# A change to a kernel

A Trainium2 kernel in raw Bass for eight cores. Each change is traced through the code before it is run; then its result is given, and at the end why.

## The inputs

From the reference program:

~~~python
D_MODEL = 1024
BATCH = 8
SEQ = 2048
DEPTH = 2
N_META = 16
BLOCK = 128
META_PAD = BLOCK - N_META
HEAD_DIM = 64
ROPE_THETA = 10000.0
NORM_EPS = 1e-6
NEG_INF = -1e30
SWA_HEADS = D_MODEL // (2 * HEAD_DIM)
SWA_KV_HEADS = SWA_HEADS // 4
SWA_GROUP = SWA_HEADS // SWA_KV_HEADS
SWA_WINDOW = 128
SWA_WIDTH = SWA_HEADS * HEAD_DIM
SWA_KV_WIDTH = SWA_KV_HEADS * HEAD_DIM
CONV_CHANNELS = D_MODEL // 2
CONV_WIDTH = 31
CONV_LN_EPS = 1e-5
SB_HEADS = D_MODEL // HEAD_DIM
SB_WIDTH = SB_HEADS * HEAD_DIM
AB_SPLITS = (SWA_WIDTH, SWA_KV_WIDTH, SWA_KV_WIDTH, SWA_WIDTH, 2 * CONV_CHANNELS, CONV_CHANNELS)
AB_IN = sum(AB_SPLITS)
AB_MIX = SWA_WIDTH + CONV_CHANNELS
SB_SPLITS = (SB_WIDTH, SB_WIDTH, SB_WIDTH, SB_WIDTH)
SB_IN = sum(SB_SPLITS)
N_EVEN = (DEPTH + 1) // 2
N_ODD = DEPTH // 2
def setup_inputs(seed: int = 0) -> dict:
    key = jax.random.key(seed)
    ks = jax.random.split(key, 16)
    f32 = jnp.float32
    nrm = lambda k, s: jax.random.normal(k, s, dtype=f32)
    return {
        "x": nrm(ks[0], (BATCH, SEQ, D_MODEL)),
        "meta_tokens": nrm(ks[1], (N_META, D_MODEL)),
        "ab_pre_norm": 1.0 + 0.05 * nrm(ks[2], (N_EVEN, D_MODEL)),
        "ab_w_in": nrm(ks[3], (N_EVEN, D_MODEL, AB_IN)) * D_MODEL ** -0.5,
        "ab_sinks": nrm(ks[4], (N_EVEN, SWA_HEADS)),
        "ab_conv_w": nrm(ks[5], (N_EVEN, CONV_WIDTH, CONV_CHANNELS)) * CONV_WIDTH ** -0.5,
        "ab_conv_b": 0.02 * nrm(ks[6], (N_EVEN, CONV_CHANNELS)),
        "ab_conv_ln_g": 1.0 + 0.05 * nrm(ks[7], (N_EVEN, CONV_CHANNELS)),
        "ab_conv_ln_b": 0.02 * nrm(ks[8], (N_EVEN, CONV_CHANNELS)),
        "ab_w_pw2": nrm(ks[9], (N_EVEN, CONV_CHANNELS, CONV_CHANNELS)) * CONV_CHANNELS ** -0.5,
        "ab_w_out": nrm(ks[10], (N_EVEN, AB_MIX, D_MODEL)) * AB_MIX ** -0.5,
        "ab_post_norm": 1.0 + 0.05 * nrm(ks[11], (N_EVEN, D_MODEL)),
        "sb_pre_norm": 1.0 + 0.05 * nrm(ks[12], (N_ODD, D_MODEL)),
        "sb_w_in": nrm(ks[13], (N_ODD, D_MODEL, SB_IN)) * D_MODEL ** -0.5,
        "sb_w_out": nrm(ks[14], (N_ODD, SB_WIDTH, D_MODEL)) * SB_WIDTH ** -0.5,
        "sb_post_norm": 1.0 + 0.05 * nrm(ks[15], (N_ODD, D_MODEL)),
    }
~~~

## The kernel

This version passes the check below. Parts that the changes do not touch are left out, as marked.

~~~python
import numpy as np
from contextlib import ExitStack
import concourse.bass as bass
import concourse.mybir as mybir
from concourse.bass_utils import run_bass_kernel_spmd
F32 = mybir.dt.float32
BF16 = mybir.dt.bfloat16
AF = mybir.ActivationFunctionType
ALU = mybir.AluOpType
D = 1024
T = 2176
NB = 17
PAD = 112
SEQ = 2048
NEG = -240000.0
NEG_SB = -30000.0
W0C = 27 * 128
NT = 256
EPS = 1e-6
# ... lines 20 to 36 stand in the diff
NROWS = 1024 + 8
class Engine:
    def __init__(self, e):
        self.e = e
        self.seen = {}
    def wait_ge(self, sem, value):
        if value > self.seen.get(sem.name, 0):
            self.seen[sem.name] = value
            self.e.wait_ge(sem, value)
class Arena:
# ... lines 47 to 50 left out
    def f32(self, n):
        assert self.off + n <= self.n, ('SBUF arena overflow', self.off, n, self.n)
        a = self.ap[:, self.off:self.off + n]
        self.off += n
        return a
    def bf16(self, n):
        w = (n + 1) // 2
        return self.f32(w).bitcast(BF16)
    def mark(self):
        return self.off
    def reset(self, m):
        self.off = m
CHUNKS = [(b0, min(2, NB - b0)) for b0 in range(0, NB, 2)]
# ... lines 64 to 81 stand in the diff
    w0_d = dt('w0', [D, W0C])
    wpw2_d = dt('wpw2', [512, 512])
    wout0_d = dt('wout0', [D, D])
    w1_d = dt('w1', [8, D, 512])
    wout1_d = dt('wout1', [D, D])
    vecs_d = dt('vecs', [128, NVEC])
    rows_d = dt('rows', [128, NROW])
    cst_d = dt('cst', [128, NCD])
# ... lines 90 to 96 stand in the diff
        def sem(name):
            return st.enter_context(nc.semaphore(name))
        def bank(i):
            return ps[:, i * 512:(i + 1) * 512]
        def bankbf(i):
            return ps[:, i * 512:(i + 1) * 512].bitcast(BF16)
        h = A.f32(NB * D).rearrange('p (b d) -> p b d', b=NB)
        cst = A.bf16(NCB)
        vecs = A.f32(NVEC)
        rows = A.f32(NROWS)
        stat = A.f32(3 * 2 * NB)
# ... lines 108 to 111 left out
        ident = cst[:, K_ID:K_ID + 128]
        tri = cst[:, K_TRI:K_TRI + 128]
        comp = cst[:, K_COMP:K_COMP + 128]
# ... lines 115 to 134 left out
        pT = [A.bf16(512) for _ in range(3)]
# ... lines 136 to 138 left out
        ptmp = A.f32(512)
        sig = ropeA
        cs = A.f32(2 * NT).rearrange('p (k n) -> p k n', k=2)
# ... lines 142 to 164 stand in the diff
        d_cst, d_cstm, d_vecs, d_sink, d_rows = sem('d_cst'), sem('d_cstm'), sem('d_vecs'), sem('d_sink'), sem('d_rows')
        d_h = [sem('d_h%d' % b) for b in range(NB)]
        d_w0, d_wpw2, d_wout0, d_cs, d_w1, d_wout1, d_out = (sem('d_w0'), sem('d_wpw2'), sem('d_wout0'), sem('d_cs'),
                                                             sem('d_w1'), sem('d_wout1'), sem('d_out'))
        s_h0, s_ones, s_halo, s_esink = sem('s_h0'), sem('s_ones'), sem('s_halo'), sem('s_esink')
        s_nact, s_rs, s_xs, s_xT, s_xn = sem('s_nact'), sem('s_rs'), sem('s_xs'), sem('s_xT'), sem('s_xn')
        s_rot = sem('s_rot')
        s_rope, s_radd = sem('s_rope'), sem('s_radd')
        s_ga, s_v, s_sig, s_u, s_gb = sem('s_ga'), sem('s_v'), sem('s_sig'), sem('s_u'), sem('s_gb')
        s_sc, s_p, s_av, s_den, s_atok = sem('s_sc'), sem('s_p'), sem('s_av'), sem('s_den'), sem('s_atok')
        s_aT, s_mixa = sem('s_aT'), sem('s_mixa')
        s_dg, s_cv, s_acc, s_y, s_stat = sem('s_dg'), sem('s_cv'), sem('s_acc'), sem('s_y'), sem('s_stat')
        s_mean, s_var, s_rstd, s_z, s_cact, s_mixc = (sem('s_mean'), sem('s_var'), sem('s_rstd'), sem('s_z'),
                                                      sem('s_cact'), sem('s_mixc'))
# ... lines 179 to 187 stand in the diff
            e.dma_start(out=rows[:, RS_SINK:RS_SINK + 8], in_=rows_d[:, R_SINK:R_SINK + 8]).then_inc(d_sink, 16)
            sp_.wait_ge(s_h0, 1)
            e.dma_start(out=h[PAD:128, 0, :], in_=meta_d).then_inc(d_h[0], 16)
            for b in range(1, NB):
                e.dma_start(out=h[:, b, :], in_=x_d[(b - 1) * 128:b * 128, :]).then_inc(d_h[b], 16)
            e.dma_start(out=rows[:, 0:1024], in_=rows_d[:, R_GPOST0:R_GPOST0 + 1024]).then_inc(d_rows, 16)
            for ch, (b0, nb) in enumerate(CHUNKS):
                sp_.wait_ge(s_rope, 5 * ch)
                e.dma_start(out=cs[:, :, 0:nb * 128], in_=rope3[:, :, b0 * 128:(b0 + nb) * 128]).then_inc(d_cs, 16)
            sp_.wait_ge(s_oe, 2 * NB)
            e.dma_start(out=rows[:, 0:1024], in_=rows_d[:, R_GPOST1:R_GPOST1 + 1024]).then_inc(d_rows, 16)
            for b in range(1, NB):
                sp_.wait_ge(s_hadd, 2 * NB + 2 * b)
                e.dma_start(out=out_d[(b - 1) * 128:b * 128, :], in_=h[:, b, :]).then_inc(d_out, 16)
            sp_.wait_ge(d_out, 16 * (NB - 1))
# ... lines 203 to 209 stand in the diff
                e.dma_start(out=wpw2[:, kc, :], in_=wpw2_d[kc * 128:(kc + 1) * 128, :]).then_inc(d_wpw2, 16)
            for kc in range(8):
                e.dma_start(out=wout0[:, kc, :], in_=wout0_d[kc * 128:(kc + 1) * 128, :]).then_inc(d_wout0, 16)
            e.memset(ubuf[:, :, 0:30], 0.0).then_inc(s_halo, 4)
            e.memset(vext[:, :, :, 64:66], 1.0).then_inc(s_ones, 1)
            for ch, (b0, nb) in enumerate(CHUNKS):
                t0, nt = b0 * 128, nb * 128
                for i in range(5):
                    po.wait_ge(s_rope, 5 * ch + i + 1)
                    if i < 4:
                        po.wait_ge(s_sc, SC0[b0])
                        e.tensor_tensor(out=qT[:, i, 0:nt], in0=ropeA[:, 0:nt], in1=ropeB[:, 0:nt],
                                        op=ALU.add).then_inc(s_radd, 1)
                    else:
                        e.tensor_tensor(out=kT[:, t0:t0 + nt], in0=ropeA[:, 0:nt], in1=ropeB[:, 0:nt],
                                        op=ALU.add).then_inc(s_radd, 1)
                for i in range(4):
                    po.wait_ge(s_cv, 8 * (4 * ch + 4))
                    po.wait_ge(s_u, 4 * ch + i + 1)
                    e.tensor_copy(out=ubuf[:, i, 0:30], in_=ubuf[:, i, nt:nt + 30]).then_inc(s_halo, 1)
                for b in range(b0, b0 + nb):
                    for half in range(2):
                        po.wait_ge(s_oe, 2 * b + half + 1)
# ... lines 233 to 246 stand in the diff
                    hs = h[:, b, half * 512:(half + 1) * 512]
                    e.tensor_tensor(out=hs, in0=hs, in1=ptmp1[:, 0:512], op=ALU.add).then_inc(s_hadd, 1)
        def pe_program(e):
# ... lines 250 to 256 left out
            def norm_transposes(n, src, uses0):
                pe.wait_ge(s_xs, n + 1)
                pe.wait_ge(uses0[0], uses0[1])
                for kc in range(8):
                    m = e.transpose(out=bankbf(0)[:, kc * 128:(kc + 1) * 128], in_=src[:, kc * 128:(kc + 1) * 128], identity=ident)
                m.then_inc(s_xT, 1)
# ... lines 263 to 265 left out
            for ch, (b0, nb) in enumerate(CHUNKS):
                nt = nb * 128
# ... lines 268 to 274 left out
                for i in range(5):
                    bk = rotate()
# ... lines 277 to 280 left out
                for i in range(0, 4, 2):
                    bk = rotate()
# ... lines 283 to 285 left out
                for bi in range(nb):
                    bk = rotate()
# ... lines 288 to 292 left out
                def side_job(k):
                    bk = rotate()
# ... lines 295 to 298 left out
                    else:
                        i = 2 * (k - 4)
                        proj(bk, 0, C_GB + i)
                        proj(bk, 256, C_GB + i + 1).then_inc(s_rot, 1)
                        freed.append((s_gb, 4 * ch + i + 2))
                side = 0
                for bi in range(nb):
                    n = b0 + bi
                    kbs = [n] + ([n - 1] if n >= 2 else []) + ([0] if n >= 1 else [])
                    mcols = [K_MCUR0 if n == 0 else K_MCUR] + ([K_MPREV] if n >= 2 else []) + ([K_MMETA] if n >= 1 else [])
                    for g in range(2):
                        rhs_q = qT[g * 64:(g + 1) * 64, :, bi * 128:(bi + 1) * 128]
                        pe.wait_ge(s_radd, 5 * (ch + 1))
                        pe.wait_ge(d_cstm, 16)
                        sc = SC0[n] + g * len(kbs)
                        for ti, kb in enumerate(kbs):
                            pe.wait_ge(s_p, sc)
                            if bi == 0 and g == 0:
# ... lines 317 to 323 stand in the diff
                            if side < 6:
                                side_job(side)
                                side += 1
                        ob = bank(7)[:, 0:260].rearrange('p (i d) -> p i d', i=4)
# ... lines 328 to 331 left out
                        for i in range(4):
                            for ti, kb in enumerate(kbs):
                                m = e.matmul(out=ob[:, i, :], lhsT=pT[ti][:, i * 128:(i + 1) * 128], rhs=vext[:, kb, g, 0:65],
# ... lines 335 to 337 left out
                    pe.wait_ge(s_xn, b0 + nb)
# ... lines 339 to 345 left out
                for i in range(4):
                    bk = rotate()
# ... lines 348 to 369 left out
                for oc in range(4):
                    bk = rotate()
# ... lines 372 to 384 left out
                for bi in range(nb):
                    for half in range(2):
                        for c in range(8):
                            m = e.matmul(out=bank([(5, 6), (4, 7)][bi][half]), lhsT=mixT[:, c, bi * 128:(bi + 1) * 128],
                                         rhs=wout0[:, c, half * 512:(half + 1) * 512], start=c == 0, stop=c == 7)
# ... lines 390 to 496 stand in the diff
                        m = e.matmul(out=bank(u % 4), lhsT=mixT1[:, c, (b - 1) * 128:b * 128],
                                     rhs=wout1[:, c, half * 512:(half + 1) * 512], start=c == 0, stop=c == 7)
                    m.then_inc(s_op, 1)
        def act_program(e):
            ac = Engine(e)
            def norm_stats(n, src, junk_, d):
                sq, lg, rs = stat[:, n:n + 1], stat[:, 34 + n:35 + n], stat[:, 68 + n:69 + n]
                ac.wait_ge(d[0], d[1])
                e.activation(out=junk_, in_=src, func=AF.Square, accum_out=sq).then_inc(s_nact, 1)
                ac.wait_ge(s_nact, 2 * n + 1)
                e.activation(out=lg, in_=sq, func=AF.Ln, scale=1.0 / D, bias=EPS).then_inc(s_nact, 1)
                ac.wait_ge(s_nact, 2 * n + 2)
                e.activation(out=rs, in_=lg, func=AF.Exp, scale=-0.5).then_inc(s_rs, 1)
            def out_stats(n, banks, junk_):
                for half in range(2):
                    ac.wait_ge(s_op, 2 * n + half + 1)
# ... lines 513 to 522 left out
            for ch, (b0, nb) in enumerate(CHUNKS):
                nt = nb * 128
# ... lines 525 to 536 left out
                def side_job(k):
                    bk = [1, 2, 3][(ROT0[ch] + 7 + nb + k) % 3]
# ... lines 539 to 564 left out
                for i in range(4):
# ... lines 566 to 568 left out
                    bk = [1, 2, 3][(ROT0[ch] + 13 + nb + i) % 3]
                    ac.wait_ge(s_cv, 8 * (4 * ch + i + 1))
                    e.activation(out=acc[:, i, 0:nt], in_=bank(bk)[:, 0:nt], func=AF.Identity,
                                 bias=vecs[:, V_CB + i:V_CB + i + 1]).then_inc(s_acc, 1)
                    ac.wait_ge(s_acc, 4 * ch + i + 1)
                    ac.wait_ge(s_stat, 4 * ch)
                    e.activation(out=ybf[:, i, 0:nt], in_=acc[:, i, 0:nt], func=AF.Copy).then_inc(s_y, 1)
                    e.activation(out=ysq[:, i, 0:nt], in_=acc[:, i, 0:nt], func=AF.Square).then_inc(s_y, 1)
                ac.wait_ge(s_stat, 4 * ch + 4)
                ac.wait_ge(s_z, 4 * ch)
                e.activation(out=mean_sb[:, 0:nt], in_=bank(4)[:, 0:nt], func=AF.Copy).then_inc(s_mean, 1)
                ac.wait_ge(s_var, ch + 1)
                e.activation(out=var_sb[:, 0:nt], in_=var_sb[:, 0:nt], func=AF.Ln, bias=1e-5).then_inc(s_lnv, 1)
                ac.wait_ge(s_lnv, ch + 1)
                e.activation(out=var_sb[:, 0:nt], in_=var_sb[:, 0:nt], func=AF.Exp, scale=-0.5).then_inc(s_rstd, 1)
                for i in range(4):
                    ac.wait_ge(s_z, 4 * ch + i + 1)
                    ac.wait_ge(s_mixc, 4 * ch)
                    e.activation(out=cact[:, i, 0:nt], in_=acc[:, i, 0:nt], func=AF.Silu, scale=vecs[:, V_LNG + i:V_LNG + i + 1],
                                 bias=vecs[:, V_LNB + i:V_LNB + i + 1]).then_inc(s_cact, 1)
                for bi in range(nb):
                    out_stats(b0 + bi, [(5, 6), (4, 7)][bi], junk)
# ... lines 591 to 629 stand in the diff
            dv = Engine(e)
            def scale_block(n, src, dst):
                dv.wait_ge(s_rs, n + 1)
                dv.wait_ge(s_xT, n)
                e.tensor_scalar(out=dst, in0=src, scalar1=stat[:, 68 + n:69 + n], scalar2=None, op0=ALU.mult).then_inc(s_xs, 1)
            def gain_block(n, gcol, dst):
                dv.wait_ge(s_xT, n + 1)
                dv.wait_ge(d_vecs, 16)
                e.tensor_tensor(out=dst, in0=bankbf(0).rearrange('p (k n) -> p k n', k=8),
                                in1=vecs[:, gcol:gcol + 8].unsqueeze(2).to_broadcast([128, 8, 128]), op=ALU.mult).then_inc(s_xn, 1)
            def out_block(n, b, banks, ptmp_):
                dv.wait_ge(s_osq, 2 * n + 2)
                e.tensor_tensor(out=osum[:, n:n + 1], in0=ostat[:, 2 * n:2 * n + 1], in1=ostat[:, 2 * n + 1:2 * n + 2],
                                op=ALU.add).then_inc(s_oss, 1)
                dv.wait_ge(s_orstd, n + 1)
                dv.wait_ge(d_rows, 16 if n < NB else 32)
# ... lines 646 to 653 left out
            for ch, (b0, nb) in enumerate(CHUNKS):
                nt = nb * 128
# ... lines 656 to 699 left out
                for i in range(4):
# ... lines 701 to 705 left out
                    for q in range(8):
# ... lines 707 to 712 left out
                        e.tensor_tensor(out=dg_all[:, (grp % 2) * 512:(grp % 2) * 512 + kk * 128].rearrange('p (k m) -> p k m', k=kk),
                                        in0=ident.unsqueeze(1).to_broadcast([128, kk, 128]),
                                        in1=vecs[:, w:w + kk].unsqueeze(2).to_broadcast([128, kk, 128]), op=ALU.mult).then_inc(s_dg, 1)
                dv.wait_ge(s_mean, ch + 1)
                e.tensor_tensor(out=var_sb[:, 0:nt], in0=mean_sb[:, 0:nt], in1=mean_sb[:, 0:nt], op=ALU.mult).then_inc(s_msq, 1)
                dv.wait_ge(s_msq, ch + 1)
                e.tensor_tensor(out=var_sb[:, 0:nt], in0=bank(5)[:, 0:nt], in1=var_sb[:, 0:nt], op=ALU.subtract).then_inc(s_var, 1)
                for i in range(4):
                    dv.wait_ge(s_y, 8 * ch + 8)
                    e.tensor_tensor(out=acc[:, i, 0:nt], in0=acc[:, i, 0:nt], in1=mean_sb[:, 0:nt], op=ALU.subtract).then_inc(s_zc, 1)
                    dv.wait_ge(s_zc, 4 * ch + i + 1)
                    dv.wait_ge(s_rstd, ch + 1)
                    e.tensor_tensor(out=acc[:, i, 0:nt], in0=acc[:, i, 0:nt], in1=var_sb[:, 0:nt], op=ALU.mult).then_inc(s_z, 1)
                for oc in range(4):
                    dv.wait_ge(s_rot, r0 + 13 + nb + oc + 1)
                    dv.wait_ge(s_gb, 4 * ch + oc + 1)
                    e.tensor_tensor(out=mixT[:, 4 + oc, 0:nt], in0=rbank(17 + nb + oc)[:, 0:nt], in1=gbT[:, oc, 0:nt],
                                    op=ALU.mult).then_inc(s_mixc, 1)
# ... lines 731 to 781 stand in the diff
            block.tensor(pe_program)
            block.scalar(act_program)
            block.vector(dve_program)
# ... lines 785 to 787 left out
def _consts():
    c = np.zeros((128, NCD), np.float32)
    K_SBM, K_MCUR, K_MPREV, K_MMETA, K_MCUR0 = D_L1M, D_L0M, D_L0M + 512, D_L0M + 1024, D_L0M + 1536
    r = np.arange(128)
    c[:, K_ID:K_ID + 128] = np.eye(128, dtype=np.float32)
# ... lines 793 to 802 stand in the diff
    c[:, K_MPREV:K_MPREV + 512] = np.tile(prev, (1, 4))
    mm = np.zeros((128, 512), np.float32)
    mm[:PAD, :] = NEG
    c[:, K_MMETA:K_MMETA + 512] = mm
    cur0 = cur.copy()
    cur0[:PAD, :] = NEG
    c[:, K_MCUR0:K_MCUR0 + 512] = np.tile(cur0, (1, 4))
    return c
def _rope_tables():
    p = np.arange(128)
# ... lines 813 to 831 left out
    return np.ascontiguousarray(np.concatenate([qperm, qs, k, ks, ga, glu, gb, v], axis=1).astype(np.float32))
# ... lines 833 to 839 left out
def _fm(vec, nchunk):
    return np.ascontiguousarray(np.asarray(vec, np.float32).reshape(nchunk, 128).T)
_NC_CACHE = {}
def kernel(x, meta_tokens, ab_pre_norm, ab_w_in, ab_sinks, ab_conv_w, ab_conv_b, ab_conv_ln_g, ab_conv_ln_b, ab_w_pw2,
           ab_w_out, ab_post_norm, sb_pre_norm, sb_w_in, sb_w_out, sb_post_norm):
    f = lambda a: np.ascontiguousarray(np.asarray(a, dtype=np.float32))
    x = f(x)
    vecs = np.zeros((128, NVEC), np.float32)
    vecs[:, V_GPRE0:V_GPRE0 + 8] = _fm(f(ab_pre_norm)[0], 8)
    vecs[:, V_GPRE1:V_GPRE1 + 8] = _fm(f(sb_pre_norm)[0], 8)
    cw = f(ab_conv_w)[0]
    vecs[:, V_CW:V_CW + 124] = cw.T.reshape(4, 128, 31).transpose(1, 0, 2).reshape(128, 124)
# ... lines 852 to 857 stand in the diff
    rows[:, R_SINK:R_SINK + 8] = f(ab_sinks)[0][None, :]
    shared = {
        'meta': f(meta_tokens), 'w0': _layout_w0(f(ab_w_in)[0]), 'wpw2': f(ab_w_pw2)[0], 'wout0': f(ab_w_out)[0],
        'w1': _layout_w1(f(sb_w_in)[0]), 'wout1': f(sb_w_out)[0], 'vecs': vecs, 'rows': rows, 'cst': _consts(),
# ... lines 862 to 869 left out
~~~

## The check

Each version is built for the chip and then run in the instruction-level simulator with its race detector on. The run must end, and the outputs must be finite and agree with the reference within bounds. A version can fail by a data race, a semaphore race, a deadlock, NaN or inf, wrong values, a read of memory that it has not written, or a refusal by the build. The simulator fills memory that was never written with NaN and refuses most reads of bytes that still belong to an earlier tile. The race detector takes semaphore waits and drains, with what follows from them, as order. Queue order serves between TensorE's matmuls and transposes, except in the row-tile case below; on another engine it does not order a compute instruction's write after an earlier compute instruction's read, whatever the distance. It also counts as data races, when nothing orders them, two engines on one PSUM bank and 32-partition quadrant, reads included; two matmuls from different row tiles of one tiling mode into one bank and quadrant; and two Pool instructions in which different Q7 cores both read or both write the same 16 partitions, the cores being counted from each operand's start partition. A wait on an engine's compute instruction covers its earlier compute instructions. Most reads of SBUF or PSUM bytes last written under another tensor's name are refused, padding included.

## Change 1, to the kernel above

~~~diff
--- before.py
+++ after.py
@@ -20,17 +20,18 @@
 C_Q, C_QS, C_K, C_KS, C_GA, C_GLA, C_GLB, C_GB, C_V = 0, 4, 8, 9, 10, 14, 18, 22, 26
 K_ID, K_TRI, K_COMP, K_ONES = 0, 128, 256, 384
 K_MASK = 512
-K_MCUR = K_MASK
+K_MCUR = 0
 K_MPREV = K_MCUR + 512
 K_MMETA = K_MPREV + 512
 K_MCUR0 = K_MMETA + 512
 K_SBM = K_MASK
-NCB = K_MASK + 5 * 512
+NCB = K_MASK + 512
 D_L0M = 512
 D_L1M = 512 + 2048
-NCD = 512 + 2048 + 2560
+NCD = 512 + 2048 + 512
 V_GPRE0, V_GPRE1, V_CW, V_CB, V_LNG, V_LNB = 0, 8, 16, 16 + 124, 16 + 128, 16 + 132
-NVEC = 16 + 136
+V_META = 16 + 136
+NVEC = 16 + 137
 R_GPOST0, R_GPOST1, R_SINK = 0, 1024, 2048
 NROW = 2048 + 8
 RS_GPOST, RS_SINK = 0, 1024
@@ -64,18 +65,21 @@
 ROT0 = [sum(21 + nb for _, nb in CHUNKS[:c]) for c in range(len(CHUNKS) + 1)]
 NTILE = [1, 2] + [3] * 15
 SC0 = [2 * sum(NTILE[:n]) for n in range(NB + 1)]
-TILES = [(j, kb) for j in range(4) for kb in range(4 * j + 4, -1, -1)]
-NTL = len(TILES)
-QK_GROUPS = [(w, t0, min(256, T - t0)) for w in (0, 1) for t0 in range(0, T, 256)]
-GROUPS = QK_GROUPS + [(3, b * 128, 128) for b in range(NB)] + [(2, t0, 256) for t0 in range(128, T, 256)]
+STEPS = [(j, m) for j in range(8) for m in range(j + 1, -1, -1)]
+NS = len(STEPS)
+CARRY = [sum(1 for _, m in STEPS[:i] if m > 0) for i in range(NS + 1)]
+GROUPS = ([('g', n) for n in range(4)] + [('q', n) for n in range(4)] + [('k', n) for n in range(5)]
+          + [('v', m) for m in range(9)])
 NG = len(GROUPS)
+UNITS = [(k, hf) for k, (kind, n) in enumerate(GROUPS) for hf in ((0, 1) if kind in 'gq' or (kind == 'k' and n < 4) else (2,))]
+UNIT0 = 6
 def col0(i):
-    j, kb = TILES[i]
-    return max(0, kb - (4 * j + 1)) * 128
-def fills(i):
-    return i >= 3 and col0(i) == 0 and (i + 1 >= NTL or col0(i + 1) == 0)
+    j, m = STEPS[i]
+    return 128 if m == j + 1 else 0
+def carried(g):
+    return CARRY[NS] * (g // NS) + CARRY[g % NS]
 def build():
-    nc = bass.Bass('TRN2', target_bir_lowering=False)
+    nc = bass.Bass('TRN2', target_bir_lowering=False, dynamic_dma_scratch_size=8192)
     dt = lambda name, shape, kind='ExternalInput': nc.dram_tensor(name, shape, F32, kind=kind).ap()
     x_d = dt('x', [SEQ, D])
     meta_d = dt('meta', [16, D])
@@ -90,7 +94,7 @@
     rope_d = dt('rope', [128, 2 * T])
     out_d = dt('out', [SEQ, D], kind='ExternalOutput')
     with ExitStack() as st:
-        NW = 53200
+        NW = 55200
         arena_t = st.enter_context(nc.sbuf_tensor('arena', [128, NW], F32))
         ps = st.enter_context(nc.psum_tensor('ps', [128, 4096], F32))
         A = Arena(arena_t, NW)
@@ -142,23 +146,27 @@
         xs = A.bf16(D)
         junk = A.bf16(D)
         den = A.f32(8)
+        cstm = A.bf16(2048)
         A.reset(base_mark)
         xn_flat = A.bf16(8 * T)
         xnT1 = xn_flat.rearrange('p (k n) -> p k n', k=8)
         wout1 = xn_flat[:, 0:8 * D].rearrange('p (k n) -> p k n', k=8)
         mixT1 = A.bf16(8 * SEQ).rearrange('p (k n) -> p k n', k=8)
-        qT1s = [A.bf16(T) for _ in range(2)]
-        kT1s = [A.bf16(T) for _ in range(2)]
-        gT1s = [A.bf16(SEQ) for _ in range(2)]
-        v1s = [A.bf16(NB * 128).rearrange('p (b d) -> p b d', b=NB) for _ in range(2)]
+        qT1s = [A.bf16(SEQ) for _ in range(2)]
+        kT1s = [A.bf16(9 * 256).rearrange('p (m r k) -> p m r k', m=9, r=2) for _ in range(2)]
+        v1s = [A.bf16(9 * 256).rearrange('p (m r d) -> p m r d', m=9, r=2) for _ in range(2)]
+        graw = A.f32(SEQ)
+        gT1 = A.bf16(SEQ)
         w1b = A.bf16(8 * 512).rearrange('p (k n) -> p k n', k=8)
         tm = A.mark()
-        e_sb = [[A.f32(512) for _ in range(2)] for _ in range(2)]
-        eP = [A.f32(512) for _ in range(2)]
-        sp = [[A.bf16(512) for _ in range(2)] for _ in range(2)]
-        a_sb = [[A.bf16(512) for _ in range(2)] for _ in range(2)]
+        e_sb = [A.f32(1024).rearrange('p (s r q) -> p s r q', s=2, r=2) for _ in range(4)]
+        sx = [A.f32(512).rearrange('p (s q) -> p s q', s=2) for _ in range(2)]
+        sp = [A.bf16(512).rearrange('p (s q) -> p s q', s=2) for _ in range(2)]
+        a_sb = [A.bf16(1024).rearrange('p (s r q) -> p s r q', s=2, r=2) for _ in range(3)]
+        if A.mark() > NW:
+            raise ValueError('SBUF')
         A.reset(tm)
-        xs1 = A.bf16(D)
+        xs1 = [A.bf16(D) for _ in range(2)]
         junk1 = A.bf16(D)
         ptmp1 = A.f32(512)
         rope3 = rope_d.rearrange('p (k n) -> p k n', k=2)
@@ -179,9 +187,11 @@
         s_op, s_osq, s_oss, s_orstd, s_oe, s_hadd = (sem('s_op'), sem('s_osq'), sem('s_oss'), sem('s_orstd'),
                                                      sem('s_oe'), sem('s_hadd'))
         s_lnv, s_msq, s_zc, s_oln = sem('s_lnv'), sem('s_msq'), sem('s_zc'), sem('s_oln')
-        s_pj, s_pv, s_pg = sem('s_pj'), sem('s_pv'), sem('s_pg')
-        s_z1, s_e, s_sp, s_P, s_eP, s_a, s_o, s_mix = (sem('s_z1'), sem('s_e'), sem('s_sp'), sem('s_P'), sem('s_eP'),
-                                                       sem('s_a'), sem('s_o'), sem('s_mix'))
+        s_pj, s_ev, s_gate = sem('s_pj'), sem('s_ev'), sem('s_gate')
+        s_pad = sem('s_pad')
+        s_z1, s_e, s_t, s_s, s_sp, s_P, s_cy, s_X, s_a, s_o, s_mix = (
+            sem('s_z1'), sem('s_e'), sem('s_t'), sem('s_s'), sem('s_sp'), sem('s_P'), sem('s_cy'), sem('s_X'), sem('s_a'),
+            sem('s_o'), sem('s_mix'))
         def sync_program(e):
             sp_ = Engine(e)
             e.dma_start(out=vecs, in_=vecs_d).then_inc(d_vecs, 16)
@@ -203,7 +213,7 @@
         def pool_program(e):
             po = Engine(e)
             e.dma_start(out=cst[:, 0:512], in_=cst_d[:, 0:512]).then_inc(d_cst, 16)
-            e.dma_start(out=cst[:, K_MASK:K_MASK + 2048], in_=cst_d[:, D_L0M:D_L0M + 2048]).then_inc(d_cstm, 16)
+            e.dma_start(out=cstm, in_=cst_d[:, D_L0M:D_L0M + 2048]).then_inc(d_cstm, 16)
             for kc in range(8):
                 e.dma_start(out=w0[:, kc, :], in_=w0_d[kc * 128:(kc + 1) * 128, :]).then_inc(d_w0, 16)
             for kc in range(4):
@@ -233,14 +243,30 @@
                         hs = h[:, b, half * 512:(half + 1) * 512]
                         e.tensor_tensor(out=hs, in0=hs, in1=ptmp[:, 0:512], op=ALU.add).then_inc(s_hadd, 1)
             po.wait_ge(s_hadd, 2 * NB)
-            e.dma_start(out=cst[:, K_MASK:K_MASK + 640], in_=cst_d[:, D_L1M:D_L1M + 640]).then_inc(d_cstm, 16)
-            for c in range(8):
+            e.dma_start(out=cst[:, K_MASK:K_MASK + 512], in_=cst_d[:, D_L1M:D_L1M + 512]).then_inc(d_cstm, 16)
+            for st_ in range(2):
+                e.memset(kT1s[st_][:, 8, :, 64:128], 0.0).then_inc(s_pad, 1)
+                e.memset(v1s[st_][:, 8, :, :], 0.0).then_inc(s_pad, 1)
+            def load_w1(c):
                 po.wait_ge(s_pj, NG * c)
                 for kc in range(8):
                     e.dma_start(out=w1b[:, kc, :], in_=w1_d[c, kc * 128:(kc + 1) * 128, :]).then_inc(d_w1, 16)
-            po.wait_ge(s_pj, NG * 8)
-            for kc in range(8):
-                e.dma_start(out=wout1[:, kc, :], in_=wout1_d[kc * 128:(kc + 1) * 128, :]).then_inc(d_wout1, 16)
+            def pair_sum(g):
+                c0 = col0(g % NS)
+                po.wait_ge(s_t, g + 1)
+                po.wait_ge(s_sp, g - 1)
+                e.tensor_tensor(out=sx[g % 2][:, :, c0:256], in0=e_sb[g % 4][:, :, 0, c0:256], in1=e_sb[g % 4][:, :, 1, c0:256],
+                                op=ALU.add).then_inc(s_s, 1)
+            load_w1(0)
+            load_w1(1)
+            for g in range(8 * NS):
+                pair_sum(g)
+                if g % NS == UNIT0 + len(UNITS) and g // NS < 6:
+                    load_w1(g // NS + 2)
+                if g == 6 * NS + UNIT0 + len(UNITS):
+                    po.wait_ge(s_pj, NG * 8)
+                    for kc in range(8):
+                        e.dma_start(out=wout1[:, kc, :], in_=wout1_d[kc * 128:(kc + 1) * 128, :]).then_inc(d_wout1, 16)
             for b in range(1, NB):
                 for half in range(2):
                     po.wait_ge(s_oe, 2 * (NB + b - 1) + half + 1)
@@ -317,7 +343,7 @@
                                 pe.wait_ge(s_oe, 2 * b0)
                             m = e.matmul(out=bank(4 + ti), lhsT=kT[g * 64:(g + 1) * 64, kb * 128:(kb + 1) * 128], rhs=rhs_q,
                                          start=True, stop=False)
-                            m = e.matmul(out=bank(4 + ti), lhsT=ident, rhs=cst[:, mcols[ti]:mcols[ti] + 512], start=False,
+                            m = e.matmul(out=bank(4 + ti), lhsT=ident, rhs=cstm[:, mcols[ti]:mcols[ti] + 512], start=False,
                                          stop=True)
                             m.then_inc(s_sc, 1)
                         for _ in range(2 if 2 * bi + g < 2 else 1):
@@ -390,107 +416,106 @@
                         m.then_inc(s_op, 1)
             pe.wait_ge(s_hadd, 2 * NB)
             for b in range(NB):
-                norm_transposes(NB + b, xs1, (s_xn, NB + b))
-            def proj_group(c, k, bk, free):
-                which, t0, nt = GROUPS[k]
-                st_ = c % 2
+                pe.wait_ge(s_xs, NB + b + 1)
+                pe.wait_ge(s_xn, NB + b - 1)
+                for kc in range(8):
+                    m_ = e.transpose(out=bankbf(b % 2)[:, kc * 128:(kc + 1) * 128], in_=xs1[b % 2][:, kc * 128:(kc + 1) * 128],
+                                     identity=ident)
+                m_.then_inc(s_xT, 1)
+            def project(c, u, bk, behind):
+                k, hf = UNITS[u]
+                kind, n = GROUPS[k]
                 pe.wait_ge(d_w1, 128 * (c + 1))
+                if hf != 1:
+                    pe.wait_ge(s_ev, NG * c + k + 1 - behind)
+                if kind == 'v':
+                    nk = 128 if n < 8 else 64
+                    pe.wait_ge(s_xn, NB + min(2 * n + 2, NB))
+                    for r in range(2):
+                        for kc in range(8):
+                            m_ = e.matmul(out=bank(bk)[0:nk, r * 128:(r + 1) * 128],
+                                          lhsT=xnT1[:, kc, 256 * n + r:256 * n + 2 * nk:2], rhs=w1b[:, kc, 256:384],
+                                          start=kc == 0, stop=kc == 7)
+                    m_.then_inc(s_pj, 1)
+                    return
+                col, t0, nt = {'q': (0, 128 + 512 * n, 512), 'k': (128, 512 * n, 512 if n < 4 else 128), 'g': (384, 128 + 512 * n, 512)}[kind]
                 pe.wait_ge(s_xn, NB + (t0 + nt) // 128)
-                pe.wait_ge(free[0], free[1])
-                for kc in range(8):
-                    if which < 3:
-                        col = [0, 128, 384][which]
-                        m = e.matmul(out=bank(bk)[:, 0:nt], lhsT=w1b[:, kc, col:col + 128], rhs=xnT1[:, kc, t0:t0 + nt],
-                                     start=kc == 0, stop=kc == 7)
-                    else:
-                        m = e.matmul(out=bank(bk)[:, 0:128], lhsT=xnT1[:, kc, t0:t0 + 128], rhs=w1b[:, kc, 256:384],
-                                     start=kc == 0, stop=kc == 7)
-                m.then_inc(s_pj, 1)
-            def read_of(c, k):
-                return (s_pg, 8 * c + k - 35 + 1) if GROUPS[k][0] == 2 else (s_pv, 35 * c + k + 1)
-            ZB = [[0, 1], [2, 3]]
-            for k in range(NG):
-                proj_group(0, k, k % 4, read_of(0, k - 4) if k >= 4 else (s_xn, 2 * NB))
-            last7 = (s_oe, 2 * NB)
-            for c in range(8):
-                st_ = c % 2
-                qT1, kT1, v1 = qT1s[st_], kT1s[st_], v1s[st_]
-                i0 = c * NTL
-                nfill = 0
-                def scores(s, i):
-                    j, kb = TILES[i]
-                    zb, c0, q0 = ZB[s][i % 2], col0(i), (4 * j + 1) * 128
-                    d = kb - (4 * j + 1)
-                    pe.wait_ge(s_e, 2 * (i0 + i - 2) + s + 1)
-                    m = e.matmul(out=bank(zb)[:, c0:512], lhsT=kT1[s * 64:(s + 1) * 64, kb * 128:(kb + 1) * 128],
-                                 rhs=qT1[s * 64:(s + 1) * 64, q0 + c0:q0 + 512], start=True, stop=not (d >= 0 or kb == 0))
-                    if d >= 0:
-                        m = e.matmul(out=bank(zb)[:, c0:c0 + 128], lhsT=ident, rhs=cst[:, K_SBM:K_SBM + 128], start=False, stop=True)
-                    elif kb == 0:
-                        m = e.matmul(out=bank(zb), lhsT=ident, rhs=cst[:, K_SBM + 128:K_SBM + 640], start=False, stop=True)
-                    m.then_inc(s_z1, 1)
-                def warm():
-                    pe.wait_ge(last7[0], last7[1])
-                    e.matmul(out=bank(7), lhsT=tri, rhs=cst[:, K_SBM + 128:K_SBM + 640], start=True, stop=True)
-                def weighted(s, i):
-                    j, kb = TILES[i]
-                    c0 = col0(i)
-                    pe.wait_ge(s_a, 2 * (i0 + i) + s + 1)
-                    if kb == 4 * j + 4:
-                        pe.wait_ge(s_mix, 4 * c + j)
-                    e.matmul(out=bank(6)[s * 64:(s + 1) * 64, c0:512], lhsT=v1[:, kb, s * 64:(s + 1) * 64],
-                             rhs=a_sb[s][i % 2][:, c0:512], start=kb == 4 * j + 4, stop=kb == 0,
-                             skip_group_check=True).then_inc(s_o, 1)
-                pe.wait_ge(s_pv, 35 * (c + 1))
-                pe.wait_ge(s_pg, 8 * (c + 1))
-                pe.wait_ge(d_cstm, 32)
-                scores(0, 0)
-                scores(1, 0)
-                filled = False
-                for i in range(NTL):
-                    j, kb = TILES[i]
-                    c0 = col0(i)
-                    if kb < 4 * j + 4:
-                        cp = col0(i - 1)
-                        for s in range(2):
-                            pe.wait_ge(s_eP, 2 * (i0 + i - 1) + s + 1)
-                            e.matmul(out=bank(4 + s)[:, cp:512], lhsT=comp, rhs=sp[s][(i - 1) % 2][:, cp:512], start=False,
-                                     stop=False, skip_group_check=True)
-                    if i + 1 < NTL:
-                        scores(0, i + 1)
-                        scores(1, i + 1)
-                    if not filled:
-                        warm()
+                for kc in [range(0, 4), range(4, 8), range(8)][hf]:
+                    m_ = e.matmul(out=bank(bk)[:, 0:nt], lhsT=w1b[:, kc, col:col + 128], rhs=xnT1[:, kc, t0:t0 + nt],
+                                  start=kc == 0, stop=kc == 7)
+                if hf != 0:
+                    m_.then_inc(s_pj, 1)
+            def scores(g):
+                c, i = g // NS, g % NS
+                j, m = STEPS[i]
+                c0 = col0(i)
+                pe.wait_ge(s_ev, NG * (c + 1))
+                pe.wait_ge(s_e, g - 1)
+                for r in range(2):
                     for s in range(2):
-                        pe.wait_ge(s_sp, 2 * (i0 + i) + s + 1)
-                        if kb == 4 * j + 4:
-                            pe.wait_ge(s_eP, 2 * (i0 + i - 1) + s + 1)
-                        e.matmul(out=bank(4 + s)[:, c0:512], lhsT=tri, rhs=sp[s][i % 2][:, c0:512], start=kb == 4 * j + 4,
-                                 stop=False, skip_group_check=True).then_inc(s_P, 1)
-                    if i >= 1:
-                        weighted(0, i - 1)
-                        weighted(1, i - 1)
-                    filled = c < 7 and nfill < NG and fills(i)
-                    if filled:
-                        proj_group(c + 1, nfill, 7, last7)
-                        last7 = read_of(c + 1, nfill)
-                        nfill += 1
-                    else:
-                        warm()
-                weighted(0, NTL - 1)
-                weighted(1, NTL - 1)
-                first = nfill
-                while c < 7 and nfill < NG:
-                    pe.wait_ge(s_e, 2 * (i0 + NTL))
-                    t = nfill - first
-                    proj_group(c + 1, nfill, t % 4, read_of(c + 1, nfill - 4) if t >= 4 else (s_e, 2 * (i0 + NTL)))
-                    nfill += 1
+                        m_ = e.matmul(out=bank(2 * (g % 2) + s)[:, 256 * r + c0:256 * r + 256],
+                                      lhsT=kT1s[c % 2][s * 64:(s + 1) * 64, m, r, :],
+                                      rhs=qT1s[c % 2][s * 64:(s + 1) * 64, 256 * j + c0:256 * j + 256],
+                                      start=r == 0, stop=r == 1 and m < j, skip_group_check=True)
+                if m >= j:
+                    mk = K_SBM + 256 * (m - j)
+                    for s in range(2):
+                        m_ = e.matmul(out=bank(2 * (g % 2) + s).rearrange('p (r q) -> p r q', r=2)[:, :, c0:c0 + 128], lhsT=ident,
+                                      rhs=cst[:, mk:mk + 256].rearrange('p (r q) -> p r q', r=2), start=False, stop=True,
+                                      skip_group_check=True)
+                m_.then_inc(s_z1, 1)
+            Pb = bank(4).rearrange('p (s q) -> p s q', s=2)
+            def sums(g):
+                i = g % NS
+                j, m = STEPS[i]
+                c0 = col0(i)
+                pe.wait_ge(s_sp, g + 1)
+                if m == j + 1:
+                    pe.wait_ge(s_X, g)
+                e.matmul(out=Pb[:, :, c0:256], lhsT=tri, rhs=sp[g % 2][:, :, c0:256], start=m == j + 1, stop=m == 0,
+                         skip_group_check=True).then_inc(s_P, 1)
+            def carry(g):
+                i = g % NS
+                c0 = col0(i)
+                if STEPS[i][1] > 0:
+                    pe.wait_ge(s_X, g + 1)
+                    e.matmul(out=Pb[:, :, c0:256], lhsT=comp, rhs=sp[g % 2][:, :, c0:256], start=False, stop=False,
+                             skip_group_check=True).then_inc(s_cy, 1)
+            def weighted(g):
+                c, i = g // NS, g % NS
+                j, m = STEPS[i]
+                c0 = col0(i)
+                pe.wait_ge(s_a, g + 1)
+                if m == j + 1:
+                    pe.wait_ge(s_mix, 8 * c + j)
+                for r in range(2):
+                    for s in range(2):
+                        m_ = e.matmul(out=bank(6)[s * 64:(s + 1) * 64, c0:256], lhsT=v1s[c % 2][:, m, r, s * 64:(s + 1) * 64],
+                                      rhs=a_sb[g % 3][:, s, r, c0:256], start=m == j + 1 and r == 0, stop=m == 0 and r == 1,
+                                      skip_group_check=True)
+                m_.then_inc(s_o, 1)
+            for u in range(len(UNITS)):
+                project(0, u, UNITS[u][0] % 4, 4)
+            pe.wait_ge(d_cstm, 32)
+            pe.wait_ge(s_pad, 4)
+            for g in range(3):
+                scores(g)
+            for g in range(8 * NS):
+                c, i = g // NS, g % NS
+                sums(g)
+                if g + 3 < 8 * NS:
+                    scores(g + 3)
+                if c < 7 and 0 <= i - UNIT0 < len(UNITS):
+                    project(c + 1, i - UNIT0, 7, 1)
+                if g >= 1:
+                    weighted(g - 1)
+                carry(g)
+            weighted(8 * NS - 1)
             pe.wait_ge(d_wout1, 128)
             for b in range(1, NB):
                 for half in range(2):
                     u = 2 * (b - 1) + half
-                    pe.wait_ge(s_mix, 32)
-                    pe.wait_ge(s_e, 2 * 8 * NTL)
+                    pe.wait_ge(s_mix, 64)
                     if u >= 4:
                         pe.wait_ge(s_oe, 2 * NB + u - 3)
                     for c in range(8):
@@ -591,39 +616,40 @@
             ac.wait_ge(s_hadd, 2 * NB)
             for b in range(NB):
                 norm_stats(NB + b, h[:, b, :], junk1, (s_hadd, 2 * b + 2))
-            def gate(c, k, bk):
-                which, t0, nt = GROUPS[k]
-                if which == 2:
-                    ac.wait_ge(s_pj, NG * c + k + 1)
-                    ac.wait_ge(s_mix, 4 * (c - 1))
-                    e.activation(out=gT1s[c % 2][:, t0 - 128:t0 - 128 + nt], in_=bank(bk)[:, 0:nt], func=AF.Silu).then_inc(s_pg, 1)
-            ZB = [[0, 1], [2, 3]]
-            for k in range(NG):
-                gate(0, k, k % 4)
-            for c in range(8):
-                i0 = c * NTL
-                nfill = 0
-                for i in range(NTL):
-                    c0 = col0(i)
-                    for s in range(2):
-                        ac.wait_ge(s_z1, 2 * (i0 + i) + s + 1)
-                        ac.wait_ge(s_a, 2 * (i0 + i - 2) + s + 1)
-                        e.activation(out=e_sb[s][i % 2][:, c0:512], in_=bank(ZB[s][i % 2])[:, c0:512], func=AF.Exp).then_inc(s_e, 1)
-                    for s in range(2):
-                        ac.wait_ge(s_e, 2 * (i0 + i) + s + 1)
-                        ac.wait_ge(s_P, 2 * (i0 + i - 1) + s + 1)
-                        e.activation(out=sp[s][i % 2][:, c0:512], in_=e_sb[s][i % 2][:, c0:512], func=AF.Ln, bias=1.0).then_inc(s_sp, 1)
-                    if c < 7 and nfill < NG and fills(i):
-                        gate(c + 1, nfill, 7)
-                        nfill += 1
-                    for s in range(2):
-                        ac.wait_ge(s_P, 2 * (i0 + i) + s + 1)
-                        ac.wait_ge(s_a, 2 * (i0 + i - 1) + s + 1)
-                        e.activation(out=eP[s][:, c0:512], in_=bank(4 + s)[:, c0:512], func=AF.Exp, scale=-1.0).then_inc(s_eP, 1)
-                first = nfill
-                while c < 7 and nfill < NG:
-                    gate(c + 1, nfill, (nfill - first) % 4)
-                    nfill += 1
+            def gates(c):
+                ac.wait_ge(s_ev, NG * c + 4)
+                ac.wait_ge(s_mix, 8 * c)
+                e.activation(out=gT1, in_=graw, func=AF.Silu).then_inc(s_gate, 1)
+            def expo(g):
+                i = g % NS
+                c0 = col0(i)
+                ac.wait_ge(s_z1, g + 1)
+                ac.wait_ge(s_a, g - 3)
+                zs = ps[:, 1024 * (g % 2):1024 * (g % 2) + 1024].rearrange('p (s r q) -> p s r q', s=2, r=2)
+                bias = vecs[:, V_META:V_META + 1] if STEPS[i][1] == 0 else 0.0
+                e.activation(out=e_sb[g % 4][:, :, :, c0:256], in_=zs[:, :, :, c0:256], func=AF.Exp, bias=bias).then_inc(s_e, 1)
+            def logs(g):
+                c0 = col0(g % NS)
+                ac.wait_ge(s_s, g + 1)
+                ac.wait_ge(s_P, g - 1)
+                ac.wait_ge(s_cy, carried(g - 1) if g >= 1 else 0)
+                e.activation(out=sp[g % 2][:, :, c0:256], in_=sx[g % 2][:, :, c0:256], func=AF.Ln, bias=1.0).then_inc(s_sp, 1)
+            def expo_sums(g):
+                c0 = col0(g % NS)
+                ac.wait_ge(s_P, g + 1)
+                ac.wait_ge(s_a, g)
+                e.activation(out=bank(5).rearrange('p (s q) -> p s q', s=2)[:, :, c0:256],
+                             in_=bank(4).rearrange('p (s q) -> p s q', s=2)[:, :, c0:256], func=AF.Exp, scale=-1.0).then_inc(s_X, 1)
+            gates(0)
+            expo(0)
+            expo(1)
+            for g in range(8 * NS):
+                logs(g)
+                if g + 2 < 8 * NS:
+                    expo(g + 2)
+                expo_sums(g)
+                if g % NS == 0 and g > 0:
+                    gates(g // NS)
             for b in range(1, NB):
                 out_stats(NB + b - 1, (0, 1) if b % 2 else (2, 3), junk1)
         def dve_program(e):
@@ -731,51 +757,71 @@
                 for bi in range(nb):
                     out_block(b0 + bi, b0 + bi, [(5, 6), (4, 7)][bi], ptmp)
             dv.wait_ge(s_hadd, 2 * NB)
+            def gain_block1(b):
+                dv.wait_ge(s_xT, NB + b + 1)
+                e.tensor_tensor(out=xnT1[:, :, b * 128:(b + 1) * 128], in0=bankbf(b % 2).rearrange('p (k n) -> p k n', k=8),
+                                in1=vecs[:, V_GPRE1:V_GPRE1 + 8].unsqueeze(2).to_broadcast([128, 8, 128]),
+                                op=ALU.mult).then_inc(s_xn, 1)
             for b in range(NB):
-                scale_block(NB + b, h[:, b, :], xs1)
-                gain_block(NB + b, V_GPRE1, xnT1[:, :, b * 128:(b + 1) * 128])
+                dv.wait_ge(s_rs, NB + b + 1)
+                dv.wait_ge(s_xT, NB + b - 1)
+                e.tensor_scalar(out=xs1[b % 2], in0=h[:, b, :], scalar1=stat[:, 68 + NB + b:69 + NB + b], scalar2=None,
+                                op0=ALU.mult).then_inc(s_xs, 1)
+                if b >= 1:
+                    gain_block1(b - 1)
+            gain_block1(NB - 1)
             def evict(c, k, bk):
-                which, t0, nt = GROUPS[k]
+                kind, n = GROUPS[k]
                 st_ = c % 2
-                if which == 2:
-                    return
                 dv.wait_ge(s_pj, NG * c + k + 1)
-                dv.wait_ge(s_o, 2 * NTL * (c - 1))
-                if which == 0:
-                    e.tensor_scalar(out=qT1s[st_][:, t0:t0 + nt], in0=bank(bk)[:, 0:nt], scalar1=0.125, scalar2=None,
-                                    op0=ALU.mult).then_inc(s_pv, 1)
-                elif which == 1:
-                    e.tensor_copy(out=kT1s[st_][:, t0:t0 + nt], in_=bank(bk)[:, 0:nt]).then_inc(s_pv, 1)
+                dv.wait_ge(s_o, NS * (c - 1))
+                if kind == 'g':
+                    dv.wait_ge(s_gate, c)
+                    m_ = e.tensor_copy(out=graw[:, 512 * n:512 * n + 512], in_=bank(bk))
+                elif kind == 'q':
+                    m_ = e.tensor_scalar(out=qT1s[st_][:, 512 * n:512 * n + 512], in0=bank(bk), scalar1=0.125, scalar2=None, op0=ALU.mult)
+                elif kind == 'k' and n < 4:
+                    m_ = e.tensor_copy(out=kT1s[st_][:, 2 * n:2 * n + 2, :, :], in_=bank(bk).rearrange('p (m k r) -> p m r k', m=2, r=2))
+                elif kind == 'k':
+                    m_ = e.tensor_copy(out=kT1s[st_][:, 8, :, 0:64], in_=bank(bk)[:, 0:128].rearrange('p (k r) -> p r k', r=2))
                 else:
-                    e.tensor_copy(out=v1s[st_][:, t0 // 128, :], in_=bank(bk)[:, 0:128]).then_inc(s_pv, 1)
-            def gated(c, i):
-                j = TILES[i][0]
-                q0 = 512 * j
-                dv.wait_ge(s_o, 2 * (c * NTL + i) + 2)
-                dv.wait_ge(s_pg, 8 * (c + 1))
-                e.tensor_tensor(out=mixT1[:, c, q0:q0 + 512], in0=bank(6), in1=gT1s[c % 2][:, q0:q0 + 512], op=ALU.mult).then_inc(s_mix, 1)
+                    nk = 128 if n < 8 else 64
+                    dv.wait_ge(s_pad, 4)
+                    m_ = e.tensor_copy(out=v1s[st_][0:nk, n, :, :], in_=bank(bk)[0:nk, 0:256].rearrange('p (r d) -> p r d', r=2))
+                m_.then_inc(s_ev, 1)
+            def product(g):
+                c0 = col0(g % NS)
+                dv.wait_ge(s_e, g + 1)
+                eb = e_sb[g % 4]
+                e.scalar_tensor_tensor(out=eb[:, :, 1, c0:256], in0=eb[:, :, 0, c0:256], scalar=1.0, in1=eb[:, :, 1, c0:256],
+                                       op0=ALU.add, op1=ALU.mult).then_inc(s_t, 1)
+            def weights(g):
+                c0 = col0(g % NS)
+                dv.wait_ge(s_t, g + 1)
+                dv.wait_ge(s_X, g + 1)
+                dv.wait_ge(s_o, g - 2)
+                X = bank(5).rearrange('p (s q) -> p s q', s=2)[:, :, c0:256]
+                e.tensor_tensor(out=a_sb[g % 3][:, :, :, c0:256], in0=e_sb[g % 4][:, :, :, c0:256],
+                                in1=X.unsqueeze(2).to_broadcast([128, 2, 2, 256 - c0]), op=ALU.mult).then_inc(s_a, 1)
+            def gated(c, j):
+                dv.wait_ge(s_o, NS * c + STEPS.index((j, 0)) + 1)
+                dv.wait_ge(s_gate, c + 1)
+                e.tensor_tensor(out=mixT1[:, c, 256 * j:256 * j + 256], in0=bank(6)[:, 0:256], in1=gT1[:, 256 * j:256 * j + 256],
+                                op=ALU.mult).then_inc(s_mix, 1)
             for k in range(NG):
                 evict(0, k, k % 4)
-            for c in range(8):
-                i0 = c * NTL
-                nfill = 0
-                for i in range(NTL):
-                    c0 = col0(i)
-                    if i >= 1 and TILES[i - 1][1] == 0:
-                        gated(c, i - 1)
-                    if c < 7 and nfill < NG and fills(i):
-                        evict(c + 1, nfill, 7)
-                        nfill += 1
-                    for s in range(2):
-                        dv.wait_ge(s_eP, 2 * (i0 + i) + s + 1)
-                        dv.wait_ge(s_o, 2 * (i0 + i - 2) + s + 1)
-                        e.tensor_tensor(out=a_sb[s][i % 2][:, c0:512], in0=e_sb[s][i % 2][:, c0:512], in1=eP[s][:, c0:512],
-                                        op=ALU.mult).then_inc(s_a, 1)
-                gated(c, NTL - 1)
-                first = nfill
-                while c < 7 and nfill < NG:
-                    evict(c + 1, nfill, (nfill - first) % 4)
-                    nfill += 1
+            product(0)
+            product(1)
+            for g in range(8 * NS):
+                c, i = g // NS, g % NS
+                if g + 2 < 8 * NS:
+                    product(g + 2)
+                if g >= 1 and STEPS[(g - 1) % NS][1] == 0:
+                    gated((g - 1) // NS, STEPS[(g - 1) % NS][0])
+                weights(g)
+                if c < 7 and 0 <= i - UNIT0 < len(UNITS) and UNITS[i - UNIT0][1] != 0:
+                    evict(c + 1, UNITS[i - UNIT0][0], 7)
+            gated(7, 7)
             for b in range(1, NB):
                 out_block(NB + b - 1, b, (0, 1) if b % 2 else (2, 3), ptmp1)
         with nc.Block() as block:
@@ -793,10 +839,10 @@
     c[:, K_TRI:K_TRI + 128] = (r[:, None] >= r[None, :]).astype(np.float32)
     c[:, K_COMP:K_COMP + 128] = (r[:, None] < r[None, :]).astype(np.float32)
     c[:, K_ONES:K_ONES + 128] = 1.0 / 512.0
-    c[:, K_SBM:K_SBM + 128] = np.where(r[:, None] < r[None, :], 0.0, NEG_SB)
-    mp = np.zeros((128, 512), np.float32)
-    mp[:PAD, :] = NEG_SB
-    c[:, K_SBM + 128:K_SBM + 640] = mp
+    for par in range(2):
+        key = 2 * r[:, None] + par
+        c[:, K_SBM + par * 128:K_SBM + par * 128 + 128] = np.where(key < 128 + r[None, :], 0.0, NEG_SB)
+        c[:, K_SBM + 256 + par * 128:K_SBM + 256 + par * 128 + 128] = np.where(key < r[None, :], 0.0, NEG_SB)
     cur = np.where(r[:, None] <= r[None, :], 0.0, NEG).astype(np.float32)
     prev = np.where(r[:, None] > r[None, :], 0.0, NEG).astype(np.float32)
     c[:, K_MCUR:K_MCUR + 512] = np.tile(cur, (1, 4))
@@ -852,6 +898,7 @@
     vecs[:, V_CB:V_CB + 4] = _fm(f(ab_conv_b)[0], 4)
     vecs[:, V_LNG:V_LNG + 4] = _fm(f(ab_conv_ln_g)[0], 4)
     vecs[:, V_LNB:V_LNB + 4] = _fm(f(ab_conv_ln_b)[0], 4)
+    vecs[:PAD // 2, V_META] = NEG_SB
     rows = np.zeros((128, NROW), np.float32)
     rows[:, R_GPOST0:R_GPOST0 + D] = f(ab_post_norm)[0][None, :]
     rows[:, R_GPOST1:R_GPOST1 + D] = f(sb_post_norm)[0][None, :]
~~~

### Trace

1. Hunks in order.
   - Constants: masks move, `NCB` 1024, `NCD` 3072, `V_META` column 152, `NVEC` 153.
   - Schedule: `STEPS` (j, m) over 256-query by 256-key tiles, `CARRY`, `GROUPS`, `UNITS`; DMA scratch 8192.
   - Arena: `NW` 55200, new `cstm`; layer-1 buffers `kT1s`, `v1s`, `graw`, `gT1`, `e_sb` x4, `sx` x2, `sp` x2, `a_sb` x3, `xs1` x2.
   - Semaphores: `s_ev`, `s_gate`, `s_pad`, `s_t`, `s_s`, `s_cy`, `s_X` come in; `s_pv`, `s_pg`, `s_eP` go.
   - Pool: mask load, pad memsets, `load_w1`, `pair_sum`.
   - PE: layer-0 masks from `cstm`; transposes on banks 0/1; `project`, `scores` (banks 0-3), `sums`/`carry` (bank 4), `weighted` (bank 6).
   - ACT: `gates`, `expo`, `logs`, `expo_sums` (bank 5).
   - DVE: pipelined norm, `evict`, `product`, `weights`, `gated`.
   - Host: parity masks and the `V_META` column.

2. Counts. NS = sum of (j+2) for j = 0..7 = 44. NG = 4+4+5+9 = 22. Units are 8+8+9+9 = 34, placed at i = 6..39. `scores(g + 3)` first meets the next head at i = 41, after the last unit. These agree.

3. Space. 55200 x 4 = 220800 bytes; 224 KiB less 8192 is 221184, so the arena itself fits. Layer 1 in words: 8704+8192+2048+2304+2304+2048+1024+2048 = 28672, then 4096+1024+512+1536 = 7168, total 35840. The visible base is 17408+512+153+1032+102 = 19207, giving 55047. Lines 108 to 111 may hold up to 153 words more; they are left out, so the sum cannot be completed and no verdict rests on it.

4. Arithmetic. Is a pair of keys per partition sound? `product` makes e1' = (1+e0)e1, `pair_sum` makes e0+e1', and Ln(1+.) is the softplus sum of both keys. X = exp(-P) includes the whole pair, so e0·X and e1'·X are the two inclusive weights. Masks: m = j+1 leaves columns 128..255 with key < r, and m = j uses key < 128 + r. At m = 8 partitions 64..127 have zero k and v from the memsets, and the mask kills them because 2·64 ≥ 128 > r. Pad tokens 0..111 are partitions 0..55 of m = 0, covered by `vecs[:PAD // 2, V_META] = NEG_SB`. The values hold.

5. PSUM flags. In `scores`, `start=r == 0` clears the bank's bits, so r = 1 overwrites its own columns, and the mask then adds. The two row tiles s = 0, 1 use different banks. In `weighted`, columns 0..127 first appear at m = j with bits left clear by the m = j+1 start, so they overwrite. `start` runs once per pair of quadrants. The written-bit behaviour described by the Trainium skill (PSUM) agrees.

6. Layer-1 norm pipeline: can PE overwrite a transpose bank that DVE still has to read? The transpose loop waits `pe.wait_ge(s_xn, NB + b - 1)`.
   - b = 2 waits NB+1: block 0 has been read from bank 0, so the reuse is ordered.
   - b = 16 waits NB+15 = 32: blocks 0..14 are read. After b = 16 is issued, `gain_block1(15)` (bank 1) and `gain_block1(16)` (bank 0) may both still be outstanding.
   `xs1[b % 2]` is held by `dv.wait_ge(s_xT, NB + b - 1)`, which covers the transposes of b-2.

7. What follows on PE is `for u in range(len(UNITS)): project(0, u, UNITS[u][0] % 4, 4)`. Unit 0 is k = 0, `('g', 0)`, bank 0. Its waits:
   - `pe.wait_ge(d_w1, 128 * (c + 1))` gives d_w1 ≥ 128, a Pool DMA issued after `s_hadd` 34. It has no dependence on layer-1 `s_xn`.
   - `pe.wait_ge(s_ev, NG * c + k + 1 - behind)` gives 0+0+1-4 = -3, which `Engine.wait_ge` drops.
   - `pe.wait_ge(s_xn, NB + (t0 + nt) // 128)` gives 17 + 640//128 = 22, already seen because 32 was waited for.

   So nothing makes PE wait for s_xn = 34 before it writes `bank(0)[:, 0:512]`. DVE's `gain_block1(NB - 1)` reads all of `bankbf(0)` only after `s_xT` 34, raised by the transposes just in front of this matmul. The removed code had `(s_xn, 2 * NB)` as the free condition for k < 4; that wait went with it.

8. Does another unit close it? k = 1 waits 17 + 1152//128 = 26 and writes bank 1, where block 15 (s_xn 33) may be unread, so the gap is the same. k = 2 uses bank 2 and waits 30. k = 3 waits 17 + 2176//128 = 34, the first wait on the whole norm, but it comes after both writes. A PE wait covers only later PE instructions. Hence PE's write and DVE's read of bank 0, all quadrants, are unordered; so are those of bank 1. The Trainium skill (PSUM) says two engines on one bank and quadrant are not arbitrated. The data is at risk too: the matmul can overwrite the transposed block 16.

9. Remaining buffers, briefly.
   - `sx[g % 2]`: `s_sp` ≥ g-1 covers `logs(g-2)`.
   - `e_sb[g % 4]`: `s_a` ≥ g-3 means `weights(g-4)` is done, which follows X, P, sp and so Pool's read.
   - `sp[g % 2]`: `s_P` ≥ g-1 and `s_cy` = carried(g-1) cover both matmuls of g-2.
   - Bank 5: `s_a` ≥ g. Bank 4: `s_X` in `carry`, or in `sums` at a new j.
   - Bank 7: behind = 1 gives `s_ev` ≥ 22(c+1)+k, the previous eviction.
   - `a_sb[g % 3]`: `s_o` ≥ g-2.

10. Deadlock? Pool at i = 40 waits s_pj = 22(c+2), reached by PE at i = 39. That needs the sums of step 39 (Pool's s_s 40 of the head, already issued) and evictions behind weights(38). No cycle shows. `wout1` waits s_pj 176 before overwriting `xn_flat`.

11. Weighing. The missing wait is a property of the program order, so a detector finds it on any schedule that reaches layer 1. The step-7 read and write of bank 0 come first, then bank 1. The unseen base size is a smaller risk that would show at build. The forecast is a data race between PE's first layer-1 projection and DVE's read of the last transposed block.

Verdict before the run: it fails with a data race (chance of passing: 4 in 100).

### Result

The version failed with a data race.

~~~text
PsumBankConflict: PSUM bank conflict (core 0): DVE READ(ps) and the earlier PE WRITE(ps) both use PSUM bank 0, partitions 0-31, and nothing orders them: the earlier instruction is PE instruction #4531 and engine DVE is only synchronized with PE instructions through #4528.
Prior Instruction I-5327 :  PE Matmult out=[dt.float32@ps_set:[[4096, 128], [1, 512]]] in=[dt.bfloat16@arena_set+43174:[[110400, 128], [1, 512]], dt.bfloat16@arena_set+93350:[[110400, 128], [1, 128]]] start_tensor_calc=False stop_tensor_calc=False tile_size=(128, 128) tile_position=(0, 0) 
Current Instruction I-18637 : DVE TensorTensor out=[dt.bfloat16@arena_set+40742:[[110400, 128], [2176, 8], [1, 128]]] in=[dt.bfloat16@ps_set:[[8192, 128], [1, 1024]], dt.float32@arena_set+17928:[[55200, 128], [1, 8], [0, 128]]] op=AluOpType.mult  update:S[s_xn]++1
~~~

## Trying a fix

Steps 7 and 8 found this fault. The message's PE Matmult I-5327 (#4531) is the first unit's write of bank 0; DVE TensorTensor I-18637 is the last `gain_block1`, ordered only through PE #4528. One wait before all units covers banks 0 and 1.

~~~diff
--- before.py
+++ after.py
@@ -495,4 +495,5 @@
                                       skip_group_check=True)
                 m_.then_inc(s_o, 1)
+            pe.wait_ge(s_xn, 2 * NB)
             for u in range(len(UNITS)):
                 project(0, u, UNITS[u][0] % 4, 4)
~~~

With `s_xn` at 34, DVE has read both transpose banks before any projection writes them, for k = 0 and k = 1 alike. DVE's norm loop needs nothing from a projection, so no cycle arises, and no space is added. The remaining risk is a second fault in the new head loop, whose printed waits, counts and mask arithmetic hold on a recount, or in a line left out. Chance of passing: 84 in 100.

The patched version passed the check.

The run confirms that `pe.wait_ge(s_xn, 2 * NB)` closes the fault, though the patched version was not run on a chip. It cures it: unit 0 needs block 16 read from bank 0, which is count 34, and the same wait covers bank 1. It gives up the overlap of the first projections with the last gains. The wait could also stand inside `project`, for head 0 only.

## Why change 1 failed

The deciding rule is in a skill page: the Trainium skill (PSUM) lets no two engines use one bank and quadrant at once, and the chip does not arbitrate. The check counts the same. Before the change, the free condition `(s_xn, 2 * NB)` for k < 4 held these writes back. A chip would be harmed too: it could collide, and the matmul can overwrite transposes not yet read (not run).

The trace in hindsight. Step 7 decided it: the first wait values, -3 and 22, leave PE free to write bank 0. Step 8 rightly found 34 first at k = 3, after the writes of k = 0 and 1. The message does not name that second place, bank 1 with block 15; the one wait of the patched version covers it too.

Step 3 left its sum open because of left-out lines. The message's addresses settle it. The DVE output 40742 less 16·128 puts `xnT1` at 38694, and 38694/2 = 19347 words of base, 140 more than 19207, so 55187 of 55200. Space was no obstacle.

The failing run stopped before the deadlock question of step 10. The patched version has the same waits there and ran to its end, so step 10 holds.

To carry over. When a phase is rewritten and its first trips reuse PSUM banks of the phase before, work out the first wait values as numbers, and look for a wait on the last reader of each bank, above all where a removed line carried it.
